# A change to a kernel

A Trainium2 kernel in Tile. Each change is traced through the code before it is run; then its result is given, and at the end why.

## The inputs

From the reference program:

~~~python
D_MODEL = 1024
BATCH = 1
SEQ = 512
DEPTH = 1
M_HEADS = 4
M_DV = 128
M_DQK = 64
M_CHUNK = 64
M_CONV = 4
A_HEADS = 8
A_DH = 64
IDX_HEADS = 8
IDX_DIM = 64
TOPK_MAX = 256
Q_BLOCK = 128
REL_BUCKETS = 32
REL_MAX_DIST = 128
D_FF = 2816
FFN_CONV = 3
EPS = 1e-6
M_WIDTH = M_HEADS * M_DV
A_WIDTH = A_HEADS * A_DH
D_MIX = M_WIDTH + A_WIDTH
IN_SIZES = (M_HEADS * M_DQK, M_HEADS * M_DQK, M_WIDTH, M_WIDTH, M_HEADS, M_HEADS,
            A_WIDTH, A_WIDTH, A_WIDTH, IDX_HEADS * IDX_DIM, IDX_DIM, IDX_HEADS)
D_IN = 2 * M_HEADS * M_DQK + 2 * M_WIDTH + 2 * M_HEADS + 3 * A_WIDTH + IDX_HEADS * IDX_DIM + IDX_DIM + IDX_HEADS
kernel_name = 'hymba_mlstm_dsa_convffn'
_first_inputs = setup_inputs
_narrow_inputs = setup_inputs
~~~

The reference program's inputs, by name, type and shape:

~~~text
x: float32 [1, 512, 1024]
norm_mix: float32 [1, 1024]
w_in: float32 [1, 1024, 3664]
mlstm_conv_w: float32 [1, 4, 512]
mlstm_conv_b: float32 [1, 512]
i_bias: float32 [1, 4]
f_bias: float32 [1, 4]
mlstm_norm: float32 [1, 512]
idx_k_norm: float32 [1, 64]
rel_bias: float32 [32, 8]
w_out: float32 [1, 1024, 1024]
norm_ffn: float32 [1, 1024]
w_up: float32 [1, 1024, 5632]
ffn_conv_w: float32 [1, 3, 5632]
ffn_conv_b: float32 [1, 5632]
w_down: float32 [1, 2816, 1024]
norm_final: float32 [1024]
~~~

## The kernel

This version passes the check below. Parts that the changes do not touch are left out, as marked.

~~~python
from collections import deque
from contextlib import ExitStack
import numpy as np
import concourse.bass as bass
import concourse.tile as tile
from concourse import mybir
from concourse._compat import with_exitstack
F32 = mybir.dt.float32
F32R = mybir.dt.float32r
BF = mybir.dt.bfloat16
AF = mybir.ActivationFunctionType
OP = mybir.AluOpType
S, D, DFF, NB = 512, 1024, 2816, 4
EPS = 1e-6
BIG = 1.0e30
MASKED = -2.0e38
TAKEN = -3.0e38
def bcast_rows(ap, n, p=128, off=0):
    return bass.AP(tensor=ap.tensor, offset=ap.offset + off, ap=[[0, p], [1, n]])
def merge(main, *sides, later=None):
    order = [((i + 0.5) / len(main), 0, i, f) for i, f in enumerate(main)]
    for n, (a, b, steps) in enumerate(sides):
        cost = [getattr(f, "cost", 1.0) for f in steps]
        at = np.cumsum(cost) - 0.5 * np.array(cost)
        order += [(a + (b - a) * at[i] / sum(cost), n + 1, i, f) for i, f in enumerate(steps)]
    for _, _, _, f in sorted(order, key=lambda z: z[:3]):
        g = later.popleft() if later else None
        f()
        if g:
            g()
@with_exitstack
def hybrid_layer(ctx: ExitStack, tc: tile.TileContext, a, out):
    nc = tc.nc
    ctx.enter_context(tc.manual_schedule())
    consts = ctx.enter_context(tc.tile_pool(name="consts", bufs=1))
    wp = ctx.enter_context(tc.tile_pool(name="weights", bufs=2))
    big = ctx.enter_context(tc.tile_pool(name="big", bufs=1))
    small = ctx.enter_context(tc.tile_pool(name="small", bufs=2))
    ps = ctx.enter_context(tc.tile_pool(name="ps", bufs=2, space=bass.MemoryType.PSUM))
    dram = ctx.enter_context(tc.tile_pool(name="dram", bufs=1, space=bass.MemoryType.DRAM))
    small.tile([128, 88], F32, name="pad", bufs=1)
    att = ExitStack()
    ap = att.enter_context(tc.tile_pool(name="att", bufs=1))
    def bank(tag):
        return ps.tile([128, 512], F32, name="bank_" + tag, tag=tag, bufs={"mm": 2, "lg": 3, "tp": 2, "av": 1}[tag])
    mm_tags = ["mm"]
    def mm_bank():
        mm_tags.append(mm_tags.pop(0))
        return bank(mm_tags[-1])
    raws, subs, nload, nsplit, first_down = [], [], [0], [0], []
    def add_raw(pieces, cuts, place=None):
        raws.append([pieces, place])
        for view, shape in cuts:
            subs.append([len(raws) - 1, view, shape, None])
    def load_to(n):
        while nload[0] < min(n, len(raws)):
            i = nload[0]
            raw = raws[i][1]
            if callable(raw):
                raws[i][1] = raw = raw()
            elif raw is None:
                raws[i][1] = raw = wp.tile([128, 2048], F32, name="raw", tag="raw", bufs=2)
            for dst, src in raws[i][0](raw):
                nc.sync.dma_start(dst, src)
            nload[0] += 1
    later = deque()
    def merged(main, *sides):
        merge(main, *sides, later=later)
        while later:
            later.popleft()()
    def split_to(n):
        while nsplit[0] < min(n, len(subs)):
            split_next()
    def split_soon(n):
        for i in range(nsplit[0], min(n, len(subs))):
            later.append(lambda i=i: split_to(i + 1))
    def split_next():
        i = nsplit[0]
# ... lines 79 to 82 left out
        hi = wp.tile([128, 1024], F32R, name="whi", tag="whi", bufs=4)
        lo = wp.tile([128, 1024], F32R, name="wlo", tag="wlo", bufs=4)
        hv = hi[:, :cnt].rearrange("p (a b) -> p a b", a=shape[0])
        lv = lo[:, :cnt].rearrange("p (a b) -> p a b", a=shape[0])
        split(hv, lv, src, nc.gpsimd if i in on_pool else None)
        subs[i][3] = (hv, lv)
        nsplit[0] += 1
        if i + 1 < len(subs) and subs[i + 1][0] != r:
            load_to(r + (5 if i + 1 >= first_down[0] else 3))
    def split(hv, lv, src, eng=None):
        nc.scalar.activation(hv, src, AF.Copy)
        (eng or nc.vector).tensor_tensor(lv, src, hv.bitcast(F32), OP.subtract)
    def cols(w, ncol, c0, width=256):
        def pieces(raw):
            dst = raw[:, :8 * width].rearrange("p (k c) -> p k c", k=8)
            src = bass.AP(tensor=w.tensor, offset=w.offset + c0, ap=[[ncol, 128], [128 * ncol, 8], [1, width]])
            return [(dst, src)]
        return pieces
    def fm_cut(j, width=256):
        return (lambda raw: raw[:, :8 * width].rearrange("p (k c) -> p k c", k=8)[:, :, j * 128:(j + 1) * 128], (8, 128))
    def tm_cut(j):
        return (lambda raw: raw.rearrange("p (k c) -> p k c", k=8)[:, 4 * j:4 * j + 4, :], (4, 256))
    def row_cut(j):
        return (lambda raw: raw[:, j * 1024:(j + 1) * 1024].rearrange("p (a b) -> p a b", a=2), (2, 512))
    def rows(w, k0):
        v = w.rearrange("o (k p) c -> (o k) p c", p=128)
        return lambda raw: [(raw.rearrange("p (k c) -> p k c", k=2), v[k0:k0 + 2].rearrange("k p c -> p k c"))]
    w_in, DIN, NF = a["w_in"], 3664, DFF // 128
    def first_pieces(raw):
        own = ((0, 2568, 256), (256, 3592, 72), (328, 1536, 8))
        def piece(c, c0, n, k0, k1):
            return raw[:, k0:k1, c:c + n], bass.AP(tensor=w_in.tensor, offset=w_in.offset + c0 + k0 * 128 * DIN,
                                                   ap=[[DIN, 128], [128 * DIN, k1 - k0], [1, n]])
        return [piece(c, c0, n, 0, 3) for c, c0, n in own] + [(x[1], x_in[1])] + [piece(0, 2568, 256, 3, 6)] + [
            piece(c, c0, n, 3, 8) for c, c0, n in own[1:]] + [piece(0, 2568, 256, 6, 8)]
    first_raw = ap.tile([128, 8, 336], F32, name="first_raw", tag="T", bufs=1)
    add_raw(first_pieces, [(lambda raw, k=k, n=n: raw[:, k:k + n, :], (n, 336)) for k, n in ((0, 3), (3, 3), (6, 2))],
            first_raw)
    for c0 in (3080, 3336):
        add_raw(cols(w_in, DIN, c0), [fm_cut(0), fm_cut(1)])
    for c0 in (1544, 1800, 2056, 2312):
        add_raw(cols(w_in, DIN, c0), [fm_cut(0), fm_cut(1)])
    add_raw(cols(w_in, DIN, 2824), [tm_cut(0), tm_cut(1)])
    for c0 in (0, 256):
        add_raw(cols(w_in, DIN, c0), [fm_cut(0), fm_cut(1)])
    for c0 in (512, 768, 1024, 1280):
        add_raw(cols(w_in, DIN, c0), [tm_cut(0), tm_cut(1)])
    for k0 in (4, 6, 0, 2):
        add_raw(rows(a["w_out"], k0), [row_cut(0), row_cut(1)])
    for c2 in range(NF // 2):
        raws.append([cols(a["w_up"], 2 * DFF, c2 * 256), None])
        raws.append([cols(a["w_up"], 2 * DFF, DFF + c2 * 256), None])
        for j in range(2):
            for r in (len(raws) - 2, len(raws) - 1):
                subs.append([r, *fm_cut(j), None])
    HF = NF // 2
    cut2 = [(k, min(2, HF - k)) for k in range(0, HF, 2)]
    tq = [dram.tile([128, 4, n, 512], F32, name=f"tq{j}") for j, (k, n) in enumerate(cut2)]
    wd = a["w_down"].rearrange("o (k p) c -> (o k) p c", p=128)
    halfbufs = []
    def half_place(i):
        def f():
            if i % 4 in (0, 2) and i < 4:
                halfbufs.append(wp.tile([128, 2048], F32, name="raw", tag="raw", bufs=2))
            return halfbufs[i % 4 // 2][:, i % 2 * 1024:(i % 2 + 1) * 1024]
        return f
    first_down.append(len(subs))
    for i, (q, f2, d2) in enumerate(((None, 0, 0), (None, 1, 0), (3, 0, 0), (0, 0, 0), (1, 0, 0), (None, 1, 1), (2, 0, 0))):
        for j, (k, n) in enumerate(cut2):
            src = (tq[j][:, q] if q is not None else
                   wd[f2 * HF + k:f2 * HF + k + n, :, d2 * 512:(d2 + 1) * 512].rearrange("k p c -> p k c"))
            view = lambda raw, n=n: raw[:, :n * 512].rearrange("p (k c) -> p k c", k=n)
# ... lines 155 to 157 left out
    def take(n=1):
        i = sub_i[0]
        sub_i[0] += n
        split_to(i + n)
        split_soon(i + n + min(look[0], 4 - n))
        return [subs[j][3] for j in range(i, i + n)]
    def mm3(ps_, lh, ll, rh, rl, first, last):
        nc.tensor.matmul(ps_, lh, rh, start=first, stop=False)
        nc.tensor.matmul(ps_, lh, rl, start=False, stop=False)
        nc.tensor.matmul(ps_, ll, rh, start=False, stop=last)
    def fm_steps(act, evac, cols_=128, tok=((0, 512),)):
        st = {}
        def open_():
            (st["w"],) = take()
            st["ps"] = mm_bank()[:cols_, :]
        def part(t0, t1, k0, k1):
            wh, wl = st["w"]
            for k in range(k0, k1):
                mm3(st["ps"][:, t0:t1], wh[:, k, :], wl[:, k, :], act[0][:, k, t0:t1], act[1][:, k, t0:t1],
                    k == 0, k == 7)
        steps = []
        for t0, t1 in tok:
            n = 2 if t1 - t0 > 256 else 4
            for k in range(0, 8, n):
                steps.append(lambda t0=t0, t1=t1, k=k, n=n: part(t0, t1, k, k + n))
# ... lines 183 to 187 left out
    def tm_steps(act, evac):
        st = {}
        steps = []
        def part(t, j):
# ... lines 192 to 197 left out
            for i in range(4):
                k = 4 * j + i
                ah, al = act[0][:, k, sl], act[1][:, k, sl]
                nc.tensor.matmul(st["ps"], ah, wh[:, i, :], start=(k == 0), stop=False)
                nc.tensor.matmul(st["ps"], al, wh[:, i, :], start=False, stop=False)
                nc.tensor.matmul(st["ps"], ah, wl[:, i, :], start=False, stop=(k == 7))
            if j == 1:
                evac(t, st["ps"])
# ... lines 206 to 210 left out
    x = [big.tile([128, D], F32, name=f"x{t}") for t in range(NB)]
    early = big.tile([128, 8 * S], F32, name="early", tag="B0")
    qv = big.tile([128, 8, S], F32, name="qv", tag="B1")
# ... lines 214 to 221 left out
    cw = consts.tile([128, 5, 4], F32)
    fw = consts.tile([128, 4, 44], F32)
    gate_b = consts.tile([128, 2, 4], F32)
    gidx = consts.tile([128, 64], F32)
    gml = big.tile([128, 512], F32, name="gml", tag="gain0")
    cds = big.tile([64, 512], F32R, name="cds", tag="gain1")
# ... lines 228 to 237 left out
    ones = consts.tile([128, 128], F32)
    nc.vector.memset(ones, 1.0)
    ident = consts.tile([128, 128], F32)
# ... lines 241 to 243 left out
    mhalf = consts.tile([128, 8], F32)
# ... lines 245 to 248 left out
    def gains(row):
        g = [big.tile([128, 512], F32, name="gain", tag=f"gain{i}") for i in range(2)]
        for i in range(2):
            nc.gpsimd.dma_start(g[i], bcast_rows(row, 512, off=i * 512))
        return g
    def rsqrt_mean(dst, ss, n):
        w = ss.shape[-1]
        nc.gpsimd.tensor_scalar(dst, ss, 1.0 / n, EPS, op0=OP.mult, op1=OP.add)
        nc.gpsimd.tensor_tensor(dst, dst, mhalf[:, :w], OP.pow)
    def to_features(src, hv, lv, t):
        for half in range(2):
            pt = bank("tp")
            for j in range(4):
                c = half * 4 + j
                nc.tensor.transpose(pt[:, j * 128:(j + 1) * 128], src[:, c * 128:(c + 1) * 128], ident)
            sl = slice(t * 128, (t + 1) * 128)
            split(hv[:, half * 4:half * 4 + 4, sl], lv[:, half * 4:half * 4 + 4, sl],
                  pt.rearrange("p (j c) -> p j c", j=4))
    hh = ap.tile([128, 8, S], F32R, name="hh", tag="A", bufs=2)
    hl = ap.tile([128, 8, S], F32R, name="hl", tag="A", bufs=2)
# ... lines 269 to 272 left out
    mq = ap.tile([128, 2, S], F32, name="mq")
    mk = ap.tile([128, 2, S], F32, name="mk")
    def norm_sq(t):
        ss = small.tile([128, 1], F32, name="ss", bufs=4)
        rs_in[t] = r = small.tile([128, 1], F32, name="r", bufs=4)
# ... lines 278 to 282 left out
        s2 = small.tile([128, 1], F32, name="ss", bufs=4)
# ... lines 284 to 288 left out
    def norm_stt(t):
        xn = xns[t] = ap.tile([128, D], F32, name="xn", tag="w5k", bufs=2)
        for hf in range(2):
            cs = slice(hf * 512, (hf + 1) * 512)
            nc.vector.scalar_tensor_tensor(xn[:, cs], x[t][:, cs], rs_in[t], pgm[hf], op0=OP.mult, op1=OP.mult)
    H = (hh, hl)
    iqS = ap.tile([128, 8, 384], F32R, name="iqS", tag="T", bufs=1)
    def to_iq(c):
        def evac(pz):
            for h, a_, b_ in ((2 * c, slice(0, 64), slice(64, 128)), (2 * c + 1, slice(64, 128), slice(0, 64))):
                nc.scalar.activation(iqS[a_, h, :], pz[a_, 128:], AF.Copy)
                nc.vector.tensor_tensor(iqS[b_, h, :], pz[a_, 128:], iqS[a_, h, :].bitcast(F32), OP.subtract)
        return evac
    misc = ap.tile([128, NB, 80], F32, name="misc")
# ... lines 303 to 338 left out
    tri_u = consts.tile([128, 128], F32)
    tri_l = consts.tile([128, 128], F32)
    identb = consts.tile([128, 128], BF)
    causal = consts.tile([128, 128], BF)
    skew = dram.tile([8, 640], F32, name="skew")
    def params_consts():
        nc.gpsimd.memset(tri_u, 0.0)
        nc.gpsimd.affine_select(out=tri_u, in_=tri_u, compare_op=OP.is_gt, fill=1.0, base=0,
                                pattern=[[-1, 128]], channel_multiplier=1)
        nc.gpsimd.memset(tri_l, 1.0)
        nc.gpsimd.affine_select(out=tri_l, in_=tri_l, compare_op=OP.is_gt, fill=0.0, base=0,
                                pattern=[[-1, 128]], channel_multiplier=1)
        nc.gpsimd.memset(causal, 0.0)
        nc.gpsimd.affine_select(out=causal, in_=causal, compare_op=OP.is_ge, fill=-BIG, base=0,
                                pattern=[[-1, 128]], channel_multiplier=1)
        nc.vector.tensor_copy(identb, ident)
    def params_bias():
        rrow = early[64:72, 0:640]
        for c0, c1 in ((0, 512), (512, 640)):
            pr = bank("tp")
            nc.tensor.matmul(pr[:8, :c1 - c0], rbs, oh[:, c0:c1], start=True, stop=True)
            nc.vector.tensor_copy(rrow[:, c0:c1], pr[:8, :c1 - c0])
        nc.gpsimd.dma_start(skew, rrow)
    bias = {}
    def params_bias2():
        bias["T"] = T = ap.tile([128, 8, 512], F32, name="T", tag="T", bufs=1)
        nc.gpsimd.dma_start(T, bass.AP(tensor=skew.tensor, offset=skew.offset, ap=[[1, 128], [640, 8], [1, 512]]))
    def backwards(v):
        (p, _), (step, n) = v.ap
        return bass.AP(tensor=v.tensor, offset=v.offset + (n - 1) * step, ap=[[p, 128], [-step, n]])
    def params_conv():
        pc = bank("tp")
        nc.tensor.transpose(pc[:, :20], crow, ident[:20, :20])
        nc.vector.tensor_copy(cw.rearrange("p a b -> p (a b)"), pc[:, :20])
        pf = bank("tp")
        for j in range(4):
            nc.tensor.transpose(pf[:, j * 44:(j + 1) * 44], frow[:, j, :], ident[:44, :44])
        nc.vector.tensor_copy(fw.rearrange("p a b -> p (a b)"), pf[:, :176])
    ikn = ap.tile([128, NB, 128], F32, name="ikn", tag="wB", bufs=3)
    ikh = ap.tile([128, S], F32R, name="ikh", tag="Q", bufs=2)
    ikl = ap.tile([128, S], F32R, name="ikl", tag="Q", bufs=2)
    iw = ap.tile([128, NB, 8], F32, name="iw")
    def misc_a():
        ssk = small.tile([128, NB], F32, name="ssk")
        for t in range(NB):
            nc.scalar.activation(ikn[:, t, :64], misc[:, t, :64], AF.Square, accum_out=ssk[:, t:t + 1])
        rk = small.tile([128, NB], F32, name="rk")
        rsqrt_mean(rk, ssk, 64)
        nc.vector.tensor_scalar(iw, misc[:, :, 64:72], float(np.float32(8 ** -0.5)), None, op0=OP.mult)
        for t in range(NB):
            for d in range(2):
                nc.vector.scalar_tensor_tensor(ikn[:, t, d * 64:(d + 1) * 64], misc[:, t, :64], rk[:, t:t + 1], gidx,
                                               op0=OP.mult, op1=OP.mult)
    def misc_b():
        pk = bank("tp")
        for t in range(NB):
            nc.tensor.transpose(pk[:, t * 128:(t + 1) * 128], ikn[:, t, :], ident)
        split(ikh, ikl, pk)
    score = {t: ap.tile([128, (t + 1) * 128], F32, name=f"score{t}") for t in range(1, NB)}
    def idx_steps():
        items = [(t, h) for h in range(8) for t in range(1, NB)]
        st = {}
        def step(i):
            if i < len(items):
# ... lines 403 to 405 left out
                q_ = iqS[:, h, (t - 1) * 128:t * 128]
                nc.tensor.matmul(st[i][:, :w], q_, ikh[:, :w], start=True, stop=False)
                nc.tensor.matmul(st[i][:, :w], q_, ikl[:, :w], start=False, stop=True)
            if 0 <= i - 1 < len(items):
                t, h = items[i - 1]
                w = (t + 1) * 128
                rl = ap.tile([128, 512], F32, name="rl", tag="wA", bufs=3)
                nc.scalar.activation(rl[:, :w], st.pop(i - 1)[:, :w], AF.Relu, scale=0.125)
                st["r", i - 1] = rl
            if i >= 2:
# ... lines 416 to 418 left out
                if h == 0:
                    nc.vector.tensor_scalar(acc[:, :w - 128], rl[:, :w - 128], iw[:, t, 0:1], None, op0=OP.mult)
                    nc.vector.scalar_tensor_tensor(acc[:, w - 128:w], rl[:, w - 128:w], iw[:, t, 0:1], causal,
                                                   op0=OP.mult, op1=OP.add)
                else:
                    nc.vector.scalar_tensor_tensor(acc[:, :w], rl[:, :w], iw[:, t, h:h + 1], acc[:, :w],
                                                   op0=OP.mult, op1=OP.add)
        return [lambda i=i: step(i) for i in range(len(items) + 2)]
    keep = {t: ap.tile([128, (t + 1) * 128], BF, name=f"keep{t}") for t in range(1, NB)}
    def top_steps(t):
        w = (t + 1) * 128
        acc = score[t][:, :w]
        m8 = {}
        def largest():
            m8[0] = small.tile([128, 8], F32, name="m8")
            nc.vector.max(m8[0], acc)
        def strike():
            nc.vector.match_replace(acc, m8[0], acc, TAKEN)
        def fin():
            nc.vector.tensor_scalar(keep[t][:, :w], acc, TAKEN, -BIG, op0=OP.not_equal, op1=OP.mult)
        return [largest, strike] * 16 + [fin]
    ig = ap.tile([128, NB, 4], F32, name="ig")
    lf = ap.tile([128, NB, 4], F32, name="lf")
    gs = ap.tile([128, NB, 4], F32, name="gs")
    rc = ap.tile([128, 4, NB, 4], F32, name="rc")
    pick = ap.tile([64, 4], F32R, name="pick")
    em = ap.tile([128, NB, 4], F32, name="em")
    G = {}
    rowsp = []
    def flat(v):
        return v.rearrange("p t h -> p (t h)")
    def gate_1():
        nc.gpsimd.tensor_scalar(cds.rearrange("p (t c) -> p t c", t=NB), ident[:64, None, :].to_broadcast([64, NB, 128]), 0.0, None,
                                op0=OP.mult)
        nc.vector.tensor_tensor(pick, ident[:64, 0:4], ident[:64, 32:36], OP.add)
        G["fp"], G["ey"], G["u1"], G["lu"], G["ru"] = (small.tile([128, NB, 4], F32, name=n)
                                                       for n in ("fp", "ey", "u1", "lu", "ru"))
        fp, ey = G["fp"], G["ey"]
        nc.vector.tensor_tensor(ig, misc[:, :, 72:76], gate_b[:, 0:1, :].to_broadcast([128, NB, 4]), OP.add)
        nc.vector.tensor_tensor(fp, misc[:, :, 76:80], gate_b[:, 1:2, :].to_broadcast([128, NB, 4]), OP.add)
        nc.vector.scalar_tensor_tensor(ey, fp, -1.0, fp, op0=OP.mult, op1=OP.min)
        nc.scalar.activation(ey, ey, AF.Exp)
    def gate_2():
        u1, ey, lu, ru = G["u1"], G["ey"], G["lu"], G["ru"]
        nc.vector.tensor_scalar(u1, ey, 1.0, None, op0=OP.add)
        nc.scalar.activation(lu, u1, AF.Ln)
        nc.vector.reciprocal(ru, u1)
        nc.vector.tensor_scalar(u1, u1, -1.0, None, op0=OP.add)
        nc.vector.tensor_tensor(ey, ey, u1, OP.subtract)
        nc.vector.tensor_tensor(ey, ey, ru, OP.mult)
    def gate_3():
        lu = G["lu"]
        nc.vector.tensor_tensor(lu, lu, G["ey"], OP.add)
        nc.vector.scalar_tensor_tensor(lf, G["fp"], 0.0, lu, op0=OP.min, op1=OP.subtract)
    def gate_4():
        pg = bank("tp")
        nc.tensor.matmul(pg[:, 0:16], tri_u, flat(lf), start=True, stop=True)
        nc.tensor.matmul(pg[:, 16:32], tri_l, flat(lf), start=True, stop=True)
        nc.tensor.matmul(pg[:, 32:48], ones, flat(lf), start=True, stop=True)
        nc.vector.tensor_copy(flat(gs), pg[:, 32:48])
        nc.vector.scalar_tensor_tensor(flat(rc[:, 0]), pg[:, 0:16], -1.0, flat(ig), op0=OP.mult, op1=OP.add)
        nc.vector.tensor_tensor(flat(rc[:, 1]), pg[:, 16:32], flat(ig), OP.add)
        nc.vector.tensor_tensor(rc[:, 2, 0:2], rc[:, 1, 0:2], gs[:, 1:3], OP.add)
        nc.vector.tensor_tensor(rc[:, 3, 0:1], rc[:, 2, 0:1], gs[:, 2:3], OP.add)
    def gate_5():
        two = ap.tile([4, 2, NB, 128], F32, name="rows2", tag="w5k", bufs=2)
        rowsp.extend([two[:, 0], two[:, 1]])
        pl = bank("tp")
        for t in range(NB):
            nc.tensor.transpose(pl[:4, t * 128:(t + 1) * 128], lf[:, t, :], ident)
        nc.scalar.activation(flat(rowsp[0]), pl[:4, :], AF.Copy)
    def gate_6():
        pb, pi = bank("tp"), bank("tp")
        for t in range(NB):
            nc.tensor.transpose(pi[:4, t * 128:(t + 1) * 128], ig[:, t, :], ident)
        for t in range(NB):
            nc.tensor.matmul(pb[:4, t * 128:(t + 1) * 128], lf[:, t, :], tri_u, start=True, stop=True)
        m, m2 = flat(rowsp[1]), flat(rowsp[0])
        nc.vector.tensor_tensor_scan(m, m2, pi[:4, :], 0.0, OP.add, OP.max)
        nc.vector.tensor_tensor(m2, pb[:4, :], m, OP.subtract)
        split(cds[0:4, :], cds[32:36, :], m2)
        G["m"] = rowsp[1]
    def gate_7():
        pm2 = bank("tp")
        for t in range(NB):
            nc.tensor.matmul(pm2[:, t * 4:(t + 1) * 4], G["m"][:, t, :], ident[:4, :4], start=True, stop=True)
        nc.scalar.activation(flat(em), pm2[:, :16], AF.Exp, scale=-1.0)
# ... lines 506 to 513 left out
    kS = big.tile([128, 8, S], F32R, name="kS", tag="B0")
    def to_aq(c):
        return lambda pz: nc.scalar.activation(aqT[:, c, :], pz, AF.Copy, scale=0.125)
    def to_ak(c):
        def evac(pz):
            k_ = ap.tile([128, S], F32, name="k_", tag="wB", bufs=3)
            nc.scalar.activation(k_, pz, AF.Copy)
            for h, a_, b_ in ((2 * c, slice(0, 64), slice(64, 128)), (2 * c + 1, slice(64, 128), slice(0, 64))):
                nc.scalar.activation(kS[a_, h, :], k_[a_, :], AF.Copy)
                (nc.gpsimd if h < 5 else nc.vector).tensor_tensor(kS[b_, h, :], k_[a_, :], kS[a_, h, :].bitcast(F32),
                                                                    OP.subtract)
        return evac
    def to_av(c2):
        return lambda t, pz: nc.scalar.activation(av[:, t, c2 * 256:(c2 + 1) * 256], pz, AF.Copy)
    ha, rsum, pout = {}, {}, {}
    qlz = ap.tile([128, 2, 2, 128], F32R, name="ql")
    def zeros():
        nc.gpsimd.tensor_scalar(qlz.rearrange("p a b c -> p (a b) c"), ident[:, None, :].to_broadcast([128, 4, 128]), 0.0,
                                None, op0=OP.mult)
    def att_steps(ts):
        items = [(t, h) for t in ts for h in range(8)]
        n = len(items)
        lg, ll, lp, qp = {}, {}, {}, {}
        def queries(j):
            t, g = divmod(j, 2)
            qd = ap.tile([128, 2, 2, 128], F32R, name="qd", tag="Q", bufs=2)
            src = aqT[:, 2 * g:2 * g + 2, t * 128:(t + 1) * 128]
            for i, a_, b_ in ((0, slice(0, 64), slice(64, 128)), (1, slice(64, 128), slice(0, 64))):
                nc.scalar.activation(qd[a_, :, i, :], src[a_], AF.Copy)
                nc.gpsimd.tensor_copy(qd[b_, :, i, :], src[a_])
            qp[j] = qd
        def second(p):
            t, c = divmod(p, 4)
            src = aqT[:, c, t * 128:(t + 1) * 128]
            for i, a_ in ((0, slice(0, 64)), (1, slice(64, 128))):
                nc.vector.tensor_tensor(qlz[a_, p % 2, i, :], src[a_], qp[p // 2][a_, c % 2, i, :].bitcast(F32), OP.subtract)
        def step(i):
            if i % 4 == 1 and i // 4 + 1 < n // 4:
                queries(i // 4 + 1)
            if i < n:
# ... lines 554 to 557 left out
                qd = qp[i // 4]
                nc.tensor.matmul(lg[i][:, :w2], qd[:, h // 2 % 2, h % 2, :], kS[:, h, :w2], start=True, stop=False)
                nc.tensor.matmul(lg[i][:, :w2], qlz[:, i // 2 % 2, h % 2, :], kS[:, h, :w2], start=False, stop=t >= 3)
                if t < 3:
                    nc.tensor.matmul(lg[i][:, :w2], identb, keep[t] if t else causal[:, None, :].to_broadcast([128, 2, 128]),
                                     start=False, stop=True)
            if 0 <= i - 3 < n:
                t, h = items[i - 3]
# ... lines 566 to 570 left out
                pT = ap.tile([128, 512], F32, name="pT", tag="wA", bufs=3)
                if t >= 3 and h % 2:
                    nc.vector.tensor_copy(pT[:, :w], pt[:, :w])
                else:
                    nc.scalar.activation(pT[:, :w], pt[:, :w], AF.Copy)
                lp[i - 3] = pT
            if 0 <= i - 1 < n:
                t, h = items[i - 1]
                w = (t + 1) * 128
                if h == 0:
                    rsum[t] = small.tile([128, 8], F32, name="rs")
                l = ap.tile([128, 512], F32, name="l", tag="wB", bufs=3)
                nm = small.tile([128, 1], F32, name="nm", bufs=4)
                nc.vector.tensor_tensor_reduce(l[:, :w], lg.pop(i - 1)[:, :w],
                                               backwards(bias["T"][:, h, :w]) if t < 3 else score[t], -1.0, 3.0e38,
                                               OP.add, OP.min, nm)
                nc.scalar.activation(l[:, :w], l[:, :w], AF.Exp, bias=nm, scale=-1.0,
# ... lines 588 to 594 left out
            if 0 <= i - 5 < n:
# ... lines 596 to 602 left out
                if h == 7:
                    rr = small.tile([128, 8], F32, name="rr")
                    nc.vector.reciprocal(rr, rsum[t])
                    ha[t] = aqT[:, :, t * 128:(t + 1) * 128]
                    nc.vector.tensor_tensor(ha[t].rearrange("p c (h d) -> p c h d", h=2),
                                            po.rearrange("p (c h d) -> p c h d", c=4, h=2),
                                            rr.rearrange("p (c h) -> p c h", c=4)[:, :, :, None].to_broadcast([128, 4, 2, 64]),
                                            OP.mult)
        def costed(i):
            def f():
                step(i)
            f.cost = items[min(i, n - 1)][0] + 2.947
            return f
        def ready():
            zeros()
            queries(0)
            second(0)
            second(1)
# ... lines 621 to 632 left out
    mv = ap.tile([128, NB, 4, 130], F32, name="mv")
    def to_conv(c):
        def evac(pz):
            y = (mq if c < 2 else mk)[:, c % 2, :]
            nc.scalar.activation(y, pz, AF.Identity, bias=cw[:, 4, c:c + 1], scale=cw[:, 3, c:c + 1])
            def tap(d):
                nc.vector.scalar_tensor_tensor(y[:, d:], pz[:, :S - d], cw[:, 3 - d, c:c + 1], y[:, d:],
                                               op0=OP.mult, op1=OP.add)
            later.extend(lambda d=d: tap(d) for d in (3, 2, 1))
        return evac
    def to_mv(c2):
        return lambda t, pz: nc.scalar.activation(mv[:, t, 2 * c2:2 * c2 + 2, :128],
                                                  pz.rearrange("p (h d) -> p h d", h=2), AF.Copy)
    past = []
    def to_mo(c2):
        return lambda t, pz: nc.vector.tensor_copy(past[0][:, t, c2 * 256:(c2 + 1) * 256], pz)
    def silus():
        nc.gpsimd.memset(mv[:, :, :, 128:130], 1.0)
        nc.scalar.activation(mq, mq, AF.Silu)
        nc.scalar.activation(mk, mk, AF.Silu)
    place = {(sb, t): (sb if t == sb else 4 + [0, 3, 5, 6][sb] + t - sb - 1) * 128
             for sb in range(NB) for t in range(sb, NB)}
    scs = {}
    den = ap.tile([128, NB, 4], F32, name="den")
    ssh = ap.tile([128, NB, 4], F32, name="ssh")
    def weight_steps():
        def decay(h):
            pcb = bank("lg")
            nc.tensor.matmul(pcb, pick[:, h:h + 1].to_broadcast([64, 128]), cds, start=True, stop=True)
            sc = (ap.tile([128, 1280], F32, name="sc", tag="w5k", bufs=2) if h < 2 else
                  past[0].rearrange("p a b -> p (a b)")[:, 2048:3328] if h == 2 else
                  qv.rearrange("p a b -> p (a b)")[:, 2048:3328])
            scs[h] = sc
# ... lines 666 to 678 left out
        def part(i):
            return ap.tile([128, S], F32R, name="part", **(dict(tag="wA", bufs=3) if i < 3 else dict(tag="wB", bufs=3) if i < 6
                                                           else dict(tag="Q", bufs=2)))
        def zeros(h):
            b_ = own[h % 2][1]
            if h == 2:
                ql["two"] = ap.tile([128, 2, S], F32R, name="mql", tag="mk")
            ql[h] = ql["two"][:, h - 2, :] if h >= 2 else ap.tile([128, S], F32R, name="mql", tag=("ql", "score3")[h])
            nc.gpsimd.tensor_scalar(ql[h][b_].rearrange("p (t c) -> p t c", t=NB),
                                    ident[b_, None, :].to_broadcast([64, NB, 128]), 0.0, None, op0=OP.mult)
        def keys(h):
            if h == 0:
                zeros(0)
                zeros(1)
            a_, b_ = own[h % 2]
            kh[h], src = part(h), mk[a_, h // 2, :]
            nc.scalar.activation(kh[h][a_], src, AF.Copy)
            nc.vector.tensor_tensor(kh[h][b_], src, kh[h][a_].bitcast(F32), OP.subtract)
            if h == 3:
                zeros(2)
                zeros(3)
        def queries(h):
            a_, b_ = own[h % 2]
            qh[h], src = part(4 + h), mq[a_, h // 2, :]
            nc.scalar.activation(qh[h][a_], src, AF.Copy)
            if h < 2:
                nc.scalar.activation(qh[h][b_], src, AF.Copy)
            else:
                nc.gpsimd.tensor_copy(qh[h][b_], src)
            nc.vector.tensor_tensor(ql[h][a_], src, qh[h][a_].bitcast(F32), OP.subtract)
        def qk(h, sb):
# ... lines 710 to 713 left out
            pq = bank("lg")
            nc.tensor.matmul(pq[:, :S - t0], kh[h][:, ks], qh[h][:, t0:], start=True, stop=False)
            nc.tensor.matmul(pq[:, :S - t0], kh[h][:, ks], ql[h][:, t0:], start=False, stop=True)
            s_ = sc[:, sb * 128:(sb + 1) * 128]
            nc.vector.scalar_tensor_tensor(s_, pq[:, o:o + 128], 0.125, s_, op0=OP.mult, op1=OP.mult)
# ... lines 719 to 730 left out
    def head_steps(pair):
# ... lines 732 to 734 left out
        def step(j):
            if j < NB:
# ... lines 737 to 739 left out
                for i, h in enumerate(hs):
                    for sb in range(t + 1):
                        o = place[sb, t]
                        nc.tensor.matmul(pn[:, i, :], scs[h][:, o:o + 128], mv[:, sb, h, :],
                                         start=(sb == 0), stop=(sb == t))
                d_ = den[:, t, cs]
                nc.vector.tensor_scalar(d_, pn[:, :, 128], -1.0, None, op0=OP.mult)
                nc.vector.tensor_tensor(d_, pn[:, :, 128], d_, OP.max)
                nc.vector.tensor_tensor(d_, d_, em[:, t, cs], OP.max)
                nc.vector.reciprocal(d_, d_)
                for i, h in enumerate(hs):
                    junk = ap.tile([128, 128], BF, name="junk", bufs=2)
                    nc.scalar.activation(junk, pn[:, i, :128], AF.Square, scale=den[:, t, h:h + 1],
                                         accum_out=ssh[:, t, h:h + 1])
                s2 = small.tile([128, 2], F32, name="s2", bufs=4)
                rsqrt_mean(s2, ssh[:, t, cs], 128)
                nc.gpsimd.tensor_tensor(s2, s2, d_, OP.mult)
                st["s", t] = s2
            if j >= 1:
                t = j - 1
                pn, s2 = st.pop(t), st.pop(("s", t))
                for i, h in enumerate(hs):
                    o_ = so[:, t, h * 128:(h + 1) * 128]
                    nc.vector.scalar_tensor_tensor(o_, pn[:, i, :128], s2[:, i:i + 1], o_, op0=OP.mult, op1=OP.mult)
        return [lambda j=j: step(j) for j in range(NB + 1)]
    past.append(big.tile([128, 8, S], F32, name="past", tag="B0"))
    so = past[0][:, 0:4, :]
    mixa = ap.tile([128, 2, 4, S], F32R, name="mixa", tag="T", bufs=1)
    def to_mix(src, mix, t):
        pt = bank("tp")
        for j in range(4):
            nc.tensor.transpose(pt[:, j * 128:(j + 1) * 128], src[:, j, :], ident)
        sl = slice(t * 128, (t + 1) * 128)
        split(mix[:, 0, :, sl], mix[:, 1, :, sl], pt.rearrange("p (j c) -> p j c", j=4))
    mm_tags[:] = ["mm", "mm", "av"]
    main = tm_steps(H, to_mv(1))
    for c2 in range(2):
        main += tm_steps(H, to_mo(c2))
    merged(main, (0.0, 0.05, decays[2:]), (0.05, 0.45, parts), (0.48, 1.0, qks),
           (0.16, 0.6, [lambda t=t: to_mix(ha[t], mixa, t) for t in range(NB)]))
    def gate_out(t):
        nc.scalar.activation(so[:, t, :], so[:, t, :], AF.Sigmoid)
        nc.gpsimd.tensor_tensor(so[:, t, :], so[:, t, :], gml, OP.mult)
    mixm = ap.tile([128, 2, 4, S], F32R, name="mixm", tag="A", bufs=2)
    def out_steps(mix, done, first, last, ahead=4):
        st = {}
        order = [(t, hf, j) for t in range(NB) for hf in range(2) for j in range(4)]
        if first:
            order[:8] = [(0, hf, j) for j in range(4) for hf in range(2)]
        if last:
            order[24:] = [(NB - 1, hf, j) for j in range(4) for hf in range(2)]
        def part(t, hf, j):
            if t == 0 and hf == 0 and j == 0:
                st["w"] = take(4)
            if j == 0:
                st[hf] = mm_bank()
            sl = slice(t * 128, (t + 1) * 128)
            wh, wl = st["w"][j]
            nc.tensor.matmul(st[hf], mix[:, 0, j, sl], wh[:, hf, :], start=(j == 0), stop=False)
            nc.tensor.matmul(st[hf], mix[:, 1, j, sl], wh[:, hf, :], start=False, stop=False)
            nc.tensor.matmul(st[hf], mix[:, 0, j, sl], wl[:, hf, :], start=False, stop=(j == 3))
            if t == NB - 1 and hf == 1 and j < ahead:
                split_to(nsplit[0] + 1)
            if j == 3:
                xs = x[t][:, hf * 512:(hf + 1) * 512]
                nc.vector.tensor_tensor(xs, st[hf], xs, OP.add)
                done(t, hf)
        return [lambda z=z: part(*z) for z in order]
    head0, head1 = head_steps(0), head_steps(1)
    main = out_steps(mixa, lambda t, hf: None, True, True)
    hm_steps = [lambda t=t: to_mix(so[:, t, :].rearrange("p (c d) -> p c d", c=4), mixm, t) for t in range(NB)]
    merged(main, (0.0, 0.355, [lambda: gate_out(0), head0[0], lambda: gate_out(1), head0[1], lambda: gate_out(2), head0[2],
                            lambda: gate_out(3), head0[3], head0[4]]),
          (0.355, 1.0, [head1[0], head1[1], head1[2], hm_steps[0], head1[3], hm_steps[1], head1[4], hm_steps[2],
                      hm_steps[3]]))
    gffn = gains(a["norm_ffn"])
    fh = big.tile([128, 8, S], F32R, name="fh", tag="B0")
    fl = big.tile([128, 8, S], F32R, name="fl", tag="B1")
    ss2 = small.tile([128, NB, 2], F32, name="ss2", bufs=1)
    def normed(t, hf):
        if hf == 0:
            xns[t] = ap.tile([128, D], F32, name="xn", tag="w5k", bufs=2)
        xn = xns[t]
        nc.scalar.activation(xn[:, hf * 512:(hf + 1) * 512], x[t][:, hf * 512:(hf + 1) * 512], AF.Square,
                             accum_out=ss2[:, t, hf:hf + 1])
        if hf == 0:
            return
        ss = small.tile([128, 1], F32, name="ss", bufs=4)
        nc.vector.tensor_tensor(ss, ss2[:, t, 0:1], ss2[:, t, 1:2], OP.add)
        r = small.tile([128, 1], F32, name="r", bufs=4)
        rsqrt_mean(r, ss, D)
        for h in range(2):
            cs = slice(h * 512, (h + 1) * 512)
            nc.vector.scalar_tensor_tensor(xn[:, cs], x[t][:, cs], r, gffn[h], op0=OP.mult, op1=OP.mult)
    def feats(t):
        to_features(xns[t], fh, fl, t)
    steps = out_steps(mixm, normed, True, True, 3)
    for i, f in enumerate(steps):
        f()
        if i in (16, 24):
            feats(i // 8 - 2)
    ffn = {}
    def conv3(y, pz, c):
        nc.scalar.activation(y, pz, AF.Identity, bias=fw[:, 3, c:c + 1], scale=fw[:, 2, c:c + 1])
        nc.vector.scalar_tensor_tensor(y[:, 2:], pz[:, :S - 2], fw[:, 0, c:c + 1], y[:, 2:], op0=OP.mult, op1=OP.add)
        nc.vector.scalar_tensor_tensor(y[:, 1:], pz[:, :S - 1], fw[:, 1, c:c + 1], y[:, 1:], op0=OP.mult, op1=OP.add)
    F = (fh, fl)
    ys = {}
    def to_gate(c):
        def evac(pz):
            ys[c] = ffn["p"].tile([128, 2, S], F32, name="yc", tag="yc", bufs=3)
            conv3(ys[c][:, 0, :], pz, c)
            nc.scalar.activation(ys[c][:, 0, :], ys[c][:, 0, :], AF.Silu)
        return evac
    def to_val(c):
        def evac(pz):
            y, g = ys.pop(c), ffn["y"]
            conv3(y[:, 1, :], pz, NF + c)
            nc.gpsimd.tensor_tensor(g[:, c, :], y[:, 0, :], y[:, 1, :], OP.mult)
            def parts():
                if c < HF:
                    split(ffn["a"][0][:, c, :], ffn["a"][1][:, c, :], g[:, c, :256])
                else:
                    nc.vector.tensor_tensor(ffn["s1"][:, c - HF, :], g[:, c - HF, 256:], g[:, c, 256:], OP.add)
            later.append(parts)
            def third():
                d = c - HF
                nc.vector.tensor_tensor(g[:, d, 256:], g[:, d, :256], g[:, d, 256:], OP.subtract)
            if c >= HF:
                later.append(third)
        return evac
    halves = ((0, 256), (256, 512))
    g0, g1 = (fm_steps(F, to_gate(c), tok=halves) for c in range(2))
    v0 = fm_steps(F, to_val(0), tok=halves)
    for f in g0[:2]:
        f()
    feats(2)
    for f in v0[:2]:
        f()
    feats(3)
    att.close()
    ffn["p"] = ctx.enter_context(tc.tile_pool(name="ffn", bufs=2))
    ffn["y"] = ffn["p"].tile([128, NF, S], F32, name="y", bufs=1)
    ffn["a"] = [ffn["p"].tile([128, HF, 256], F32R, name=n, bufs=1) for n in ("gh", "gl")]
    ffn["s1"] = ffn["p"].tile([128, HF, 256], F32, name="s1", bufs=1)
    prep = ffn["p"].tile([128, 4, 512], F32, name="prep", tag="s2", bufs=1)
    def prep_steps(k):
        def load():
            nc.gpsimd.dma_start(prep.rearrange("p (f d) c -> p f (d c)", f=2),
                                bass.AP(tensor=wd.tensor, offset=wd.offset + k * 128 * D,
                                        ap=[[D, 128], [HF * 128 * D, 2], [1, D]]))
        def comb(o, x_, y_):
            nc.vector.tensor_tensor(prep[:, o, :], prep[:, x_, :], prep[:, y_, :], OP.subtract)
        def store():
            nc.gpsimd.dma_start(tq[k // 2][:, :, k % 2, :], prep)
        def rest():
            pass
        return [load, rest, rest, rest, lambda: comb(0, 1, 0), lambda: comb(1, 3, 1), lambda: comb(3, 3, 0),
                lambda: comb(2, 2, 3), rest, store, rest, rest]
    main = g1[:2] + g0[2:] + v0[2:] + g1[2:] + fm_steps(F, to_val(1))
    for c in range(2, NF):
        main += fm_steps(F, to_gate(c)) + fm_steps(F, to_val(c))
    merged(main, (0.0, 0.99, [f for k in range(HF) for f in prep_steps(k)]))
    gfin = gains(a["norm_final"])
    pair = [[bank(tag) for tag in tags] for tags in (("lg", "lg"), ("lg", "tp"), ("tp", "av"), ("mm", "mm"))]
    y, s1 = ffn["y"], ffn["s1"]
    s2 = ffn["p"].tile([128, HF, 256], F32, name="s2", tag="s2", bufs=1)
    ops = [ffn["a"], [big.tile([128, HF, 256], F32R, name=n, tag=t) for n, t in (("bh", "B0"), ("bl", "B1"))]]
    thirds = [slice(0, 4), slice(4, 8), slice(8, HF)]
    def operand(i, src):
        return [lambda z=z: split(ops[i % 2][0][:, z, :], ops[i % 2][1][:, z, :], src[:, z, :]) for z in thirds]
    def add(b, t2, d2):
        def f(t):
            xs = x[2 * t2 + t][:, d2 * 512:(d2 + 1) * 512]
            nc.vector.tensor_tensor(xs, pair[b][t], xs, OP.add)
        return [lambda t=t: f(t) for t in range(2)]
    def second(z):
        nc.vector.tensor_tensor(s2[:, z, :], s1[:, z, :], y[:, z, :256], OP.subtract)
    def fourth(z):
        nc.vector.tensor_tensor(s2[:, z, :], y[:, HF + z.start:HF + z.stop, :256], s2[:, z, :], OP.subtract)
    def mm_down(i, c, t, w, b_, c0=0, c1=512, first=False, last=False):
        (gh, gl), (wh, wl) = ops[i % 2], w
        sl, cs = slice(t * 128, (t + 1) * 128), slice(c0, c1)
        nc.tensor.matmul(b_[:, cs], gh[:, c, sl], wh[:, cs], start=first, stop=False, skip_group_check=True)
        nc.tensor.matmul(b_[:, cs], gl[:, c, sl], wh[:, cs], start=False, stop=False, skip_group_check=True)
        nc.tensor.matmul(b_[:, cs], gh[:, c, sl], wl[:, cs], start=False, stop=last, skip_group_check=True)
    def product(i, b, fresh, chunks):
        st = {}
        def part(k, n, j, t):
            if j == 0 and t == 0:
                (st["w"],) = take()
            mm_down(i, k + j, t, [w_[:, j, :] for w_ in st["w"]], pair[b][t], first=fresh and k + j == 0, last=k + j == HF - 1)
        return [lambda k=k, n=n, j=j, t=t: part(k, n, j, t) for k, n in chunks for j in range(n) for t in range(2)]
    o_v = out.rearrange("b (t p) d -> (b t) p d", p=128)
    fin = {}
    def final(t, c0, c1, sums=None):
        if sums:
            b_, e0, e1 = sums
            nc.vector.tensor_tensor(x[t][:, e0:e1], b_, x[t][:, e0:e1], OP.add)
        if t not in fin:
            fin[t] = [ffn["p"].tile([128, D], F32, name="xn", tag="yc", bufs=3), small.tile([128, 3], F32, name="ssf"), 0, None]
        xn, ssf, i, sofar = fin[t]
        if sums and t == NB - 1:
            nc.vector.tensor_tensor_reduce(xn[:, c0:c1], x[t][:, c0:c1], x[t][:, c0:c1], 1.0, 0.0, OP.mult, OP.add,
                                           ssf[:, i:i + 1])
        else:
            nc.scalar.activation(xn[:, c0:c1], x[t][:, c0:c1], AF.Square, accum_out=ssf[:, i:i + 1])
        ms = small.tile([128, 1], F32, name="ms", bufs=4)
        if i == 0:
            nc.vector.tensor_scalar(ms, ssf[:, 0:1], 1.0 / D, EPS, op0=OP.mult, op1=OP.add)
        else:
            nc.vector.scalar_tensor_tensor(ms, ssf[:, i:i + 1], 1.0 / D, sofar, op0=OP.mult, op1=OP.add)
        fin[t][2:] = [i + 1, ms]
        if c1 - c0 == 512:
            (nc.vector if sums else nc.gpsimd).tensor_tensor(x[t][:, c0:c1], x[t][:, c0:c1], gfin[c0 // 512], OP.mult)
        elif c1 == 512:
            nc.vector.tensor_tensor(x[t][:, :512], x[t][:, :512], gfin[0], OP.mult)
    def store(t):
        xn, _, _, ms = fin[t]
        r = small.tile([128, 1], F32, name="r", bufs=4)
        nc.gpsimd.tensor_tensor(r, ms, mhalf[:, :1], OP.pow)
        nc.vector.tensor_scalar(xn[:, :512], x[t][:, :512], r, None, op0=OP.mult)
        nc.sync.dma_start(o_v[t][:, :512], xn[:, :512])
        nc.scalar.activation(xn[:, 512:], x[t][:, 512:], AF.Copy, scale=r)
        nc.scalar.dma_start(o_v[t][:, 512:], xn[:, 512:])
    a12, a22, s3 = y[:, HF:, :256], y[:, HF:, 256:], y[:, :HF, 256:]
    run = ((0, 0, True, operand(1, a12) + [lambda z=z: second(z) for z in thirds]),
           (1, 1, True, operand(2, s2) + add(0, 0, 0)),
           (2, 2, True, operand(3, s1) + add(1, 0, 0) + [lambda z=z: fourth(z) for z in thirds]),
           (3, 3, True, operand(4, s3) + add(2, 0, 1) + add(0, 0, 1)),
           (4, 2, False, operand(5, s2) + add(3, 1, 1) + add(0, 1, 1)),
           (5, 3, False, operand(6, a22) + add(2, 1, 1) + add(0, 1, 0)))
    for i, b, fresh, sides in run:
        merge(product(i, b, fresh, cut2), (0.0, 0.95, sides), later=later)
    ends = add(3, 0, 1) + [lambda: final(0, 0, 512), lambda: final(0, 512, 1024), lambda: store(0),
                           lambda: final(1, 0, 512), lambda: final(1, 512, 1024), lambda: store(1),
                           lambda: final(2, 512, 1024), lambda: final(3, 512, 1024)]
    merge(product(6, 2, False, cut2[:4]), (0.0, 1.0, ends), later=later)
    while later:
        later.popleft()()
    ws = [(k + j, [w_[:, j, :] for w_ in w]) for (k, n), w in zip(cut2[4:], take(2)) for j in range(n)]
    own = bank("lg")
    for c, w in ws:
        mm_down(6, c, 0, w, pair[2][0], last=c == HF - 1)
    final(2, 0, 512, (pair[2][0], 0, 512))
    store(2)
    for c, w in ws:
        mm_down(6, c, 1, w, pair[2][1], 0, 256, last=c == HF - 1)
    final(3, 0, 256, (pair[2][1], 0, 512))
    for c, w in ws:
        mm_down(6, c, 1, w, own, 256, 512, first=c == ws[0][0], last=c == HF - 1)
    final(3, 256, 512, (own[:, 256:], 256, 512))
    store(3)
def bucket_onehot():
    d = np.maximum(np.arange(640) - 127, 0)
    f = np.log(np.maximum(d, 1).astype(np.float32) / np.float32(16)) / np.float32(np.log(8.0)) * np.float32(16)
    large = np.minimum(16 + f.astype(np.int32), 31)
    b = np.where(d < 16, d, large)
    return (b[None, :] == np.arange(32)[:, None]).astype(np.float32)
_INS = ['x', 'norm_mix', 'w_in', 'mlstm_conv_w', 'mlstm_conv_b', 'i_bias', 'f_bias', 'mlstm_norm', 'idx_k_norm',
        'rel_bias', 'w_out', 'norm_ffn', 'w_up', 'ffn_conv_w', 'ffn_conv_b', 'w_down', 'norm_final']
def kernel(**inputs):
    import concourse.bacc as _bacc
    from concourse.bass_utils import run_bass_kernel_spmd as _run
    nc = _bacc.Bacc("TRN2", target_bir_lowering=False, num_devices=1)
    given = {n: inputs[n] for n in _INS}
    given["onehot"] = bucket_onehot()
    arrays, args = {}, {}
    for name, v in given.items():
        v = np.ascontiguousarray(v)
        arrays[f"in_{name}_dram"] = v
        args[name] = nc.dram_tensor(f"in_{name}_dram", v.shape, mybir.dt.from_np(v.dtype), kind="ExternalInput").ap()
    out = nc.dram_tensor("out_0_dram", (1, S, D), F32, kind="ExternalOutput").ap()
    with tile.TileContext(nc) as tc:
        hybrid_layer(tc, args, out)
    r = _run(nc, [arrays], core_ids=[0])
    return r.results[0]["out_0_dram"]
~~~

## The check

Each version is built for the chip and then run in the instruction-level simulator with its race detector on. The run must end, and the outputs must be finite and agree with the reference within bounds. A version can fail by a data race, a semaphore race, a deadlock, NaN or inf, wrong values, a read of memory that it has not written, or a refusal by the build. The simulator fills memory that was never written with NaN and refuses most reads of bytes that still belong to an earlier tile. Tile gives a tile its slot at its first write; tiles of one tag take their slots in the order in which the code first writes them, while other ready work may be reordered; a deadlock over slots is found when the kernel is built.

## Change 1, to the kernel above

~~~diff
--- before.py
+++ after.py
@@ -951,7 +951,7 @@
             nc.vector.scalar_tensor_tensor(ms, ssf[:, i:i + 1], 1.0 / D, sofar, op0=OP.mult, op1=OP.add)
         fin[t][2:] = [i + 1, ms]
         if c1 - c0 == 512:
-            (nc.vector if sums else nc.gpsimd).tensor_tensor(x[t][:, c0:c1], x[t][:, c0:c1], gfin[c0 // 512], OP.mult)
+            nc.vector.tensor_tensor(x[t][:, c0:c1], x[t][:, c0:c1], gfin[c0 // 512], OP.mult)
         elif c1 == 512:
             nc.vector.tensor_tensor(x[t][:, :512], x[t][:, :512], gfin[0], OP.mult)
     def store(t):
@@ -968,12 +968,13 @@
            (2, 2, True, operand(3, s1) + add(1, 0, 0) + [lambda z=z: fourth(z) for z in thirds]),
            (3, 3, True, operand(4, s3) + add(2, 0, 1) + add(0, 0, 1)),
            (4, 2, False, operand(5, s2) + add(3, 1, 1) + add(0, 1, 1)),
-           (5, 3, False, operand(6, a22) + add(2, 1, 1) + add(0, 1, 0)))
+           (5, 3, False, operand(6, a22) + add(2, 1, 1) + add(0, 1, 0) +
+            [lambda: final(0, 0, 512), lambda: final(1, 0, 512), lambda: final(2, 512, 1024)]))
     for i, b, fresh, sides in run:
-        merge(product(i, b, fresh, cut2), (0.0, 0.95, sides), later=later)
-    ends = add(3, 0, 1) + [lambda: final(0, 0, 512), lambda: final(0, 512, 1024), lambda: store(0),
-                           lambda: final(1, 0, 512), lambda: final(1, 512, 1024), lambda: store(1),
-                           lambda: final(2, 512, 1024), lambda: final(3, 512, 1024)]
+        merge(product(i, b, fresh, cut2), (0.0 if i else 0.2, 0.95 if i else 1.0, sides), later=later)
+    rest = [lambda: None]
+    ends = add(3, 0, 1) + [lambda: final(0, 512, 1024)] + rest + [lambda: final(1, 512, 1024), lambda: store(0)] + rest + [
+        lambda: store(1), lambda: final(3, 512, 1024)]
     merge(product(6, 2, False, cut2[:4]), (0.0, 1.0, ends), later=later)
     while later:
         later.popleft()()
~~~

### Trace

1. The diff, in order.
   - Hunk 1, in `final`: the 512-wide gain multiply `x[t] * gfin` always runs on VectorE. Without `sums` it ran on GpSimd.
   - Hunk 2a: the run tuple of product 5 gains `final(0, 0, 512)`, `final(1, 0, 512)` and `final(2, 512, 1024)`. These touch x0, x1, x2 and the tags `yc`, `ssf`, `ms`.
   - Hunk 2b: the side window of product 0 becomes 0.2 to 1.0. The others keep 0.0 to 0.95.
   - Hunk 2c: `ends` is rebuilt with `rest = [lambda: None]`, and its three early finals are gone.

2. The VectorE multiply. Operands are fp32 SBUF tiles `x[t]` and `gfin[c0 // 512]`, both [128, 512] and both starting at partition 0. The output goes in place with identical patterns. VectorE accepts this, and the sum-branch already used that form. The Square on ScalarE reads x before the multiply rewrites it, a write-after-read over a tile that Tile tracks. This hunk closes.

3. Is any half of x finished too early? The adds, by `x[2 * t2 + t]` and `d2`:
   - x0, x1 first half: `add(0, 0, 0)` in run 1 and `add(1, 0, 0)` in run 2, nothing later.
   - x0, x1 second half: `add(2, 0, 1)` and `add(0, 0, 1)` in run 3, `add(3, 0, 1)` in `ends`.
   - x2, x3 second half: `add(3, 1, 1)` and `add(0, 1, 1)` in run 4, `add(2, 1, 1)` in run 5.
   - x2, x3 first half: `add(0, 1, 0)` in run 5, then pair[2] and, for x3, `own` in the tail.
   
   `final(0, 0, 512)` and `final(1, 0, 512)` follow every add of their halves. `final(2, 512, 1024)` stands after `add(2, 1, 1)` in the same side list. In `ends`, `final(0, 512, 1024)` and `final(1, 512, 1024)` follow `add(3, 0, 1)`. The values are right.

4. The window of product 0. Six sides: three of `operand(1, a12)` and three of `second`. Their positions run from 0.2 + 0.8/12 = 0.267 to 0.933, all within the merge. Product 1 reads `ops[1]` and run 1's `operand(2, s2)` reads s2, both traced after this merge ends. Nothing is read before its writer, so this closes.

5. The `ends` list. It has 9 entries: two adds, final 0, a no-op, final 1, `store(0)`, a no-op, `store(1)`, final 3. Each store comes after both halves of its t. `getattr(f, "cost", 1.0)` handles the plain lambdas. `rest` inside `prep_steps` is a local function of its own and is not affected.

6. Tag `yc`, bufs=3. `fin[t]` takes one `xn`. The older `yc` tiles were the `ys` of the FFN, each popped and last read by `to_val`. First writes now come in the order xn0, xn1, xn2, filling three slots. xn3 is first written by `final(3, 512, 1024)`, after `store(0)`, whose output DMAs are xn0's last accesses. The code order permits that slot, so `yc` closes.

7. Tag `ms`, bufs=4. New sequence: 0a, 1a, 2a (run 5), then 0b, 1b, 3a, 2b, 3b, 3c. 1b is the fifth and needs one free slot. 0a's last reader is the instruction that writes 0b, which is earlier. 3a is the sixth, and 1a's last reader writes 1b, again earlier. By 2b, `store(0)` and `store(1)` have read 0b and 1b, so with allocation from free slots 2a and 3a may both live. No shortage is shown here.

8. Tag `ssf`. The line is `small.tile([128, 3], F32, name="ssf")`, with no `bufs`, in `small = ... tile_pool(name="small", bufs=2)`. So there are two slots. Could three ssf tiles be live together? In the new order on ScalarE:
   - run 5, first: Square of x0[:, :512], `accum_out=ssf0[:, 0:1]`, first write, slot A.
   - run 5, second: Square of x1[:, :512], `accum_out=ssf1[:, 0:1]`, slot B.
   - run 5, third: Square of x2[:, 512:], `accum_out=ssf2[:, 0:1]`, first write, needs A or B.
   - `ends`: Square of x0[:, 512:] with `ssf0[:, 1:2]`, then its read by the `ms` instruction.
   - `ends`: Square of x1[:, 512:] with `ssf1[:, 1:2]`, then its read.

9. What frees A? A tile's release depends on all its accessors. The handle is kept in `fin[0]`, and the next `final(0, ...)` unpacks that same `ssf`, so column 1 of ssf0 is written in `ends`. A is therefore free only after `final(0, 512, 1024)`, and B only after `final(1, 512, 1024)`. Both are coded after ssf2's first write. In the old order `final(0, 0, 512), final(0, 512, 1024)` and then both of t=1 preceded `final(2, 512, 1024)`, so at most two were pending.

10. Could the blocked Square be passed over? The kernel enters `tc.manual_schedule()`, whose body is not printed. Its name and the hand-merged step lists indicate that each engine keeps the code's order. The blocked write and the instruction that would free its slot are both ScalarE ACTIVATEs: `final(2, 512, 1024)` ahead of `final(0, 512, 1024)`. The Trainium skill, in its PSUM page, describes the ScalarE queue as strict FIFO, so at run time the later one cannot overtake. Only reordering at build could help. Nothing in the data forbids that, since x0's second half needs just `add(3, 0, 1)`.

11. Does other printed code respect that limit? In the norm code, `xn` with tag `w5k`, bufs=2, is reused for t=2 in `normed(2, 0)` at step 19, while `feats(0)` is placed at step 16. That placement puts xn0's last read before the third first write. It fits a schedule in which the code order must free slots first.

12. The remaining places. ssf3 in `final(3, 512, 1024)` comes after `final(0, ...)` and `final(1, ...)`, so it alone would fit. The `ssf` width of 3 covers the three parts of t=3. PSUM banks are unchanged: pair[3] is read in `ends` after product 5, and pair[0] and pair[2] in run 5 after products 0 and 4.

13. Weighing: values, operands, `yc` and `ms` hold up. The one fault is three simultaneously open `ssf` tiles in two slots. ssf2's first write on ScalarE waits for ssf0 or ssf1, each released only by work coded behind it on ScalarE. The forecast is a slot deadlock found when the kernel is built, with a small reserve for a builder that reorders around it.

Verdict before the run: it deadlocks (chance of passing: 7 in 100).

### Result

The version deadlocked.

~~~text
DeadlockException: Deadlock detected!
Tile ssf_5622 (needed by I-5623, InstActivation from kernel.py::946) is waiting for a slot of tag 'ssf' (without tag= or offset=, a tile's tag is its name) of pool 'small' (bufs=2); all of that tag's slots are held by ssf_5593, ssf_5610.
If the tiles on a line above must be live at the same time, raise bufs= for their tag or give some of them another tag.
  line 1014, in kernel: with tile.TileContext(nc) as tc:
~~~

## Trying a fix

Steps 8 and 9 found it: `ssf_5622` is the tile of `final(2, 512, 1024)`, and `ssf_5593` and `ssf_5610` are those of t=0 and t=1, holding both slots (bufs=2) of pool `small`. A third slot is needed; the early finals can then stay.

~~~diff
--- before.py
+++ after.py
@@ -39,5 +39,5 @@
     ps = ctx.enter_context(tc.tile_pool(name="ps", bufs=2, space=bass.MemoryType.PSUM))
     dram = ctx.enter_context(tc.tile_pool(name="dram", bufs=1, space=bass.MemoryType.DRAM))
-    small.tile([128, 88], F32, name="pad", bufs=1)
+    small.tile([128, 80], F32, name="pad", bufs=1)
     att = ExitStack()
     ap = att.enter_context(tc.tile_pool(name="att", bufs=1))
@@ -938,5 +938,5 @@
             nc.vector.tensor_tensor(x[t][:, e0:e1], b_, x[t][:, e0:e1], OP.add)
         if t not in fin:
-            fin[t] = [ffn["p"].tile([128, D], F32, name="xn", tag="yc", bufs=3), small.tile([128, 3], F32, name="ssf"), 0, None]
+            fin[t] = [ffn["p"].tile([128, D], F32, name="xn", tag="yc", bufs=3), small.tile([128, 3], F32, name="ssf", bufs=3), 0, None]
         xn, ssf, i, sofar = fin[t]
         if sums and t == NB - 1:
~~~

Three slots hold t=0, 1 and 2; t=3 comes after the last reads of t=0 and t=1. The third slot costs 32 bytes per partition with padding, and the unused `pad` shrinks from 352 to 320, so the pool total should stay. The other tags fit: `yc` frees a slot by `store(0)` before t=3, and `ms` drops each partial at the next. The remaining risk is another fault that the deadlock hid. Chance of passing: 90 in 100.

The patched version passed the check.

The run confirms that three `ssf` slots suffice beside `ms` at four and `yc` at three; the patched version was not run on a chip. The patch cures the fault for the check and keeps every line of the change and its early finals. It gives up only eight columns of `pad`, a tile that nothing can read.

## Why change 1 failed

The rule comes from the message and the pool's declaration: a tag without its own `bufs` takes its pool's, here two, and Tile frees a slot only after the tile's last accessor. Before the change, both finals of t=0 and both of t=1 stood ahead of `final(2, 512, 1024)`. Each `ssf` among them had its last read before the next but one was first written, so at most two were open.

On a chip. The build stops while the instructions are being ordered, so no program exists and nothing reaches a chip.

The trace in hindsight. The forecast was right, and steps 8 and 9 decided it. Step 10 was a guess about `tc.manual_schedule()`, whose body is not printed, and step 11 inferred it from the `w5k` placement; the result settles that no reordering saved the build. Recounted: sides of product 0 at 0.267 to 0.933, nine entries in `ends`, `normed(2, 0)` at step 19 after `feats(0)` at 16, and the `ms` sequence of nine all hold. One detail in steps 10 and 13 is off: the last accessor of ssf0 is not the ScalarE ACTIVATE of `final(0, 512, 1024)` but the VectorE `scalar_tensor_tensor` that reads `ssf[:, 1:2]` after it; that read needs the ACTIVATE's output, so the cycle stands. The failing build stopped on `ssf` and left the closings for `yc` and `ms` in steps 6 and 7 untested; the patched version passed with three and four slots there, which bears them out.

To carry over. When a change moves a tile's first write earlier or its last access later, as with the first part of a multi-part accumulation here, count for each tag, including those that fall back to the pool's `bufs`, how many tiles, the oldest included, are first written before the last access of the oldest; where each engine keeps the code's order and every access that would free a slot needs work coded behind the waiting first write on its engine, that number must not exceed the tag's slots.
